# A change to a kernel

A Trainium2 kernel in raw Bass. Each change is traced through the code before it is run; then its result is given, and at the end why.

## The inputs

From the reference program:

~~~python
D_MODEL = 1024
BATCH = 1
SEQ = 256
DEPTH = 2
N_META = 16
BLOCK = 128
PAD = BLOCK - N_META
ROPE_THETA = 10000.0
NORM_EPS = 1e-6
MASK_VALUE = -1e30
MLA_HEADS = 8
MLA_Q_LORA = 256
MLA_KV_LORA = 128
MLA_NOPE = 64
MLA_ROPE = 32
MLA_V = 64
MLA_QK = MLA_NOPE + MLA_ROPE
SB_HEADS = 8
SB_HEAD_DIM = 64
DIFF_HEADS = 4
DIFF_HEAD_DIM = 64
DIFF_V_DIM = 2 * DIFF_HEAD_DIM
N_BRANCHES = 3
MLA_OUT = MLA_HEADS * MLA_V
SB_OUT = SB_HEADS * SB_HEAD_DIM
DIFF_QK = DIFF_HEADS * 2 * DIFF_HEAD_DIM
DIFF_OUT = DIFF_HEADS * DIFF_V_DIM
BRANCH_WIDTH = MLA_OUT + SB_OUT + DIFF_OUT
D_FF = 4 * D_MODEL
IN_SIZES = (MLA_Q_LORA, MLA_KV_LORA, MLA_ROPE,
            SB_OUT, SB_OUT, SB_OUT,
            DIFF_QK, DIFF_QK, DIFF_OUT,
            N_BRANCHES * D_MODEL)
IN_COLS = sum(IN_SIZES)
MOBA_HEAD_DIM = 128
MOBA_HEADS = D_MODEL // (2 * MOBA_HEAD_DIM)
MOBA_BLOCK = 256
MOBA_TOPK = 3
MOBA_QBLOCK = 32
GLA_DV = 128
GLA_HEADS = D_MODEL // (2 * GLA_DV)
GLA_DK = GLA_DV // 2
def setup_inputs(seed=0):
    out = dict(first_inputs(seed))
    for name, value in second_inputs(seed + 1).items():
        if name != "x":
            out[name + "_2"] = value
    return out
def setup_inputs(seed=0):
    import zlib
    import numpy as np
    out = dict(_drawn_inputs(seed))
    spreads = {}
    factors = {'mla_cq_norm_g': 8.0,
     'mla_ckv_norm_g': 6.136,
     'mla_q_norm_g': 8.0,
     'mla_k_norm_g': 7.693,
     'diff_q_norm_g': 3.447,
     'diff_k_norm_g': 3.57,
     'diff_out_norm_g': 3.11,
     'gate_b': 6.011,
     'rpe_bias_2': 10.772,
     'ev_gk_b_2': 8.0,
     'ev_norm_2': 27.923,
     'od_a_log_2': 3.989,
     'od_norm_2': 34.313}
    for name, (base, spread) in spreads.items():
        noise = np.random.default_rng([zlib.crc32(name.encode()), seed]).standard_normal(out[name].shape)
        drawn = base * np.exp(spread * noise) if base else spread * noise
        out[name] = __import__('jax').numpy.asarray(drawn.astype(out[name].dtype))
    for name, factor in factors.items():
        out[name] = (out[name] * factor).astype(out[name].dtype)
    return out
~~~

## The kernel

This version passes the check below. Parts that the changes do not touch are left out, as marked.

~~~python
import math
from contextlib import contextmanager
import numpy as np
import concourse.bass as bass
from concourse import mybir
F32 = mybir.dt.float32
ALU = mybir.AluOpType
ACT = mybir.ActivationFunctionType
AX = mybir.AxisListType.X
P = 128
D = 1024
DC = D // P
SEQ = 256
META = 16
T = META + SEQ
DEPTH = 2
# ... lines 17 to 19 left out
TILES = [(0, META), (META, P), (META + P, P)]
# ... lines 21 to 29 left out
CH = 64
# ... lines 31 to 33 left out
FOUR, HALVES, MOST = (0, 1, 2, 3), (0, 0, 1, 1), (0, 0, 0, 1)
# ... lines 35 to 51 left out
    for t, (t0, n) in enumerate(TILES):
# ... lines 53 to 74 left out
def shape_constants():
# ... lines 76 to 117 left out
    first = 2 * len(HALVES[::2])
# ... lines 119 to 129 left out
    at, out = 0, {}
# ... lines 131 to 151 left out
def dense_parts():
    def wide(name, index, c0, n, rows=D, step=256, r0=0):
        return [(name, index, r0, rows, c0 + s * step, step) for s in range(n)]
    parts = []
    for L in range(DEPTH):
# ... lines 157 to 177 left out
DENSE = dense_parts()
# ... lines 179 to 184 left out
class Done:
    def __init__(self, nc, name, known):
        self.sem, self.n, self.known = nc.alloc_semaphore(name), 0, known.get(name, {})
        self.at, self.turns, self.loop = {}, {}, None
    def up(self, instruction, *what):
        instruction.then_inc(self.sem, 1)
        self.n += 1
        if what:
            self.at[what] = self.n
        return self.n
    def mark(self, *what):
        self.at[what] = self.n
    def of(self, *what):
        return self.known.get(what, 1)
# ... lines 199 to 205 left out
class Ring:
# ... lines 207 to 210 left out
    def landed(self, n):
        return self.ready[n % self.depth], 16 * (n // self.depth + 1)
def advance(steps, n):
    for _ in range(n):
        next(steps, None)
def run(steps):
    for _ in steps:
        pass
def take_turns(parts):
    while parts:
        parts = [p for p in parts if next(p, "end") != "end"]
def build(nc, io, out_ap, known):
    te, ve, ac, po, sp = nc.tensor, nc.vector, nc.scalar, nc.gpsimd, nc.sync
    sb = nc.alloc_sbuf_tensor
    PS = nc.alloc_psum_tensor("PS", [P, 8, 512], F32)
# ... lines 226 to 231 left out
    X, H = sb("X", [P, DC, T], F32), sb("H", [P, DC, T], F32)
# ... lines 233 to 235 left out
    ST = sb("ST", [P, 512], F32)
    EPSC = sb("EPSC", [P, 4], F32)
    ARENA_N = 19608
    AR = sb("AR", [P, ARENA_N], F32)
    WD, WM = sb("wdense", [P, 4, WSLOT], F32), sb("wmoe", [P, 6, WSLOT], F32)
# ... lines 241 to 243 left out
    dense = Ring(WD, 4, [nc.alloc_semaphore(f"dense_landed{s}") for s in range(4)])
    experts_landed = [[nc.alloc_semaphore(f"experts_landed{r}_{L}") for r in range(RING)] for L in range(DEPTH)]
# ... lines 246 to 253 left out
    POS = Done(nc, "po_done", known)
    dense_at = known.get("dense_at", {})
    bank_of = {}
    def flat(a, n, *dims):
        ap = a[:, 0:n]
        if len(dims) == 1:
            return ap.rearrange("p (a b) -> p a b", a=dims[0])
        if len(dims) == 2:
            return ap.rearrange("p (a b c) -> p a b c", a=dims[0], b=dims[1])
        return ap
    def area(at, *dims):
        n = int(np.prod(dims))
        assert at + n <= ARENA_N, (at, n)
        return flat(AR[:, at:at + n], n, *dims[:-1])
    def cst(name, parts=P):
        a, w = CONST_AT[name]
        return CST[0:parts, a:a + w]
# ... lines 271 to 279 left out
    def ps(*what):
        return PS[:, bank_of.get(what, 0), :]
    ident, ones = cst("ident"), cst("ones")
    ONE = EPSC[:, 2:3]
    S = SEQ
    X2, H2 = X[:, :, META:T], H[:, :, 0:S]
# ... lines 286 to 288 left out
    BR = area(0, 12, T)
    A0 = 12 * T
    SQX, LTMP = area(32 * T, DC, T), area(A0 + DC * T, 2, 64)
    WORK, CQ, KR = area(A0, 4800), area(A0 + 4800, 3, T), area(A0 + 4800 + 3 * T, 3, 32)
    A1 = A0 + 4800 + 3 * T + 96
    QTM, KTM, VTM = area(A1, 3, 8, 96), area(A1 + 2304, 3, 8, 96), area(A1 + 4608, 3, 8, 64)
    QT, KT = area(A1 + 6144, 8, T), area(A1 + 6144 + 8 * T, 8, T)
    SQK = flat(wm_flat, 8 * T, 8)
    SVT = flat(wm_flat[:, 8 * T:], 1536, 3, 8)
    A2 = A1 + 8 * T + 1536
    DQ, DK, DV = area(A2, 3, 8, 64), area(A2 + 1536, 3, 8, 64), area(A2 + 3072, 3, 4, 128)
    DQT, DKT = area(A2 + 4608, 4, T), area(A2 + 4608 + 4 * T, 4, T)
    ROPE_D = WM[:, ADA + 1:ADA + 3].rearrange("p s w -> p (s w)")
# ... lines 302 to 308 stand in the diff
    MIXED_AT += [wm_flat[:, (ADA + 2) * WSLOT + D + 512 * j:(ADA + 2) * WSLOT + D + 512 * j + 512] for j in range(2)]
    MIXED_AT += [AR[:, A1 + 4624 + 512 * j:A1 + 4624 + 512 * j + 512] for j in range(3)]
    MIXED = [[x.rearrange("p (k w) -> p k w", k=4) for x in MIXED_AT[4 * j:4 * j + 4]] for j in range(2)]
    FF_AT = [[j for j, d in enumerate(DENSE) if d[0] == "w_ff1" and d[1] == L][0] for L in range(DEPTH)]
    def quarters(n):
        w = WD[:, n % 4, :].rearrange("p (k w) -> p k w", k=DC)
        return [w[:, 4 * k:4 * k + 4, P * f:P * f + P] for k in range(2) for f in range(2)]
    def halves(L):
        lo = META if L == DEPTH - 1 else 0
# ... lines 318 to 325 stand in the diff
    def asked(L):
        return SEGS if L < DEPTH - 1 else SEGS[:2]
    def wide(L):
        return SW if L < DEPTH - 1 else SW - META
    def in_turn(*order):
        for steps, n in order:
            for _ in range(n):
                yield next(steps, None)
    def beside_sb(dq, dk, dv, rope_dq, rope_dk, gate, dqt, dkt):
# ... lines 335 to 342 left out
    def odd_order(ba, qkv, silu, qk, p0, p1, v0, v1, gate, gated, chunks, out):
        return in_turn((ba, 1), (qkv, 1), (ba, 1), (qkv, 1), (ba, 1), (qkv, 1), (ba, 1), (qkv, 2), (p0, 1), (p1, 1), (silu, 1), (p0, 1), (qkv, 1), (p0, 1),
                       (p1, 1), (silu, 1), (qkv, 1), (p1, 1), (qkv, 1), (silu, 1), (qkv, 1), (silu, 1), (qkv, 3),
                       (silu, 1), (qkv, 1), (silu, 1), (qkv, 3), (silu, 1), (qkv, 1), (silu, 1), (qk, 1), (qkv, 1), (qk, 1),
                       (qk, 1), (qk, 1), (qkv, 1), (qk, 1), (qk, 1), (qk, 1), (qkv, 1), (qk, 1), (qk, 1), (qk, 1),
                       (qkv, 1), (qk, 1), (qk, 1), (qkv, 1), (p0, 1), (p1, 1), (qkv, 1), (p0, 1), (p1, 1), (qkv, 1),
                       (p0, 1), (p1, 1), (silu, 1), (gate, 1), (silu, 1), (silu, 1),
                       (p0, 1), (p1, 1), (silu, 1), (gate, 1), (p0, 1), (p1, 1), (v0, 1),
                       (p0, 1), (p1, 1), (gate, 1), (p0, 1), (p1, 1), (v1, 1), (gate, 1),
                       (p0, 1), (p1, 1), (gate, 1), (p0, 1), (p1, 1), (gate, 1),
                       (p0, 1), (p1, 1), (gate, 1), (p0, 1), (p1, 1), (gate, 1),
                       (p0, 1), (p1, 1), (gated, 1), (p0, 1), (p1, 1), (gated, 1), (p0, 1), (chunks, 1), (p1, 1),
                       (chunks, 2), (out, 1), (chunks, 2), (out, 1), (chunks, 1), (out, 2), (chunks, 2), (out, 1), (chunks, 1), (out, 2),
                       (chunks, 2), (out, 1), (chunks, 1), (out, 5))
    F, RL = area(0, 32, T), area(32 * T, 8, T)
    SQF = area(0, DC, T)
    WA = [WORK[:, SW * j:SW * (j + 1)] for j in range(8)]
    PT0 = [WORK[:, 8 * SW + j * 656:8 * SW + j * 656 + T] for j in range(2)]
    PT1 = [WORK[:, 8 * SW + j * 656 + T:8 * SW + (j + 1) * 656] for j in range(2)]
    E_MIX, E_MQ, E_MK, E_MV = area(0, DC, S), area(2048, 4, S), area(3072, 4, S), area(4096, 2, 512)
    E_GQ, E_GK, E_GV, E_GG = area(5120, 2, S), area(5632, 2, S), area(6144, 2, 512), area(7168, 4, S)
    E_GL, E_RB, E_RPB, E_BIAS = area(8192, S), area(8448, 4, 512), area(10496, 4, P), area(11008, 4, 384)
    E_PB = [area(12544 + 384 * j, 384) for j in range(2)]
    E_PT = [area(8448 + 384 * j, 384) for j in range(4)]
    E_LG, E_BC, E_KE, E_QE, E_KN = [area(14080 + 512 * j, 2, S) for j in range(5)]
    E_DL, E_KNT, E_OG = area(16640, 2, 4), area(16648, 2, S), area(17160, 4, S)
    E_ATM, E_STA = area(18184, 4, 2, CH), area(18696, 2, P)
    skew = nc.dram_tensor("skew", (P, 4, 512), F32, kind="Internal").ap()
    O_MIX, O_GATE, O_KV, O_QC = area(0, DC, S), area(2048, 8, S), area(4096, 16, S), area(8192, 8, S)
    O_BA, O_BETA, O_GD, O_SP, O_EA = (area(10240, 2, 16), area(10272, 2, 8), area(10288, 2, 8), area(10304, 2, 8),
                                     area(10320, 8))
# ... lines 374 to 380 left out
    CHUNKS = [(0, 0), (0, 1), (1, 0), (1, 1)]
    HALF = [slice(0, CH), slice(CH, P)]
    O_Q, O_K, O_V = area(8192, 4, 8, CH), area(4096, 4, 8, CH), area(6144, 4, 8, CH)
    O_FOURS = [x[:, :, 4 * q:4 * q + 4, :] for x in (O_Q, O_K, O_V) for q in range(2)]
    O_HALVES = [area(4 * S * j, 4, 4, CH) for j in range(2)]
# ... lines 386 to 428 left out
    def summed(c):
# ... lines 430 to 450 left out
        before = done.n
# ... lines 452 to 458 left out
    def tensor_program():
        PE, VE, AC = PES[0], VES[0], ACS[0]
# ... lines 461 to 480 left out
        def take(k, w):
            n = uses[0]
            uses[0] += 1
            te.wait_ge(*dense.landed(n))
            return dense.slot(n, k, w)
        def used(n=None):
# ... lines 487 to 494 left out
        def feature_steps(what, src, kc, width, n_slots, readers, fresh=None, first=0):
# ... lines 496 to 538 left out
        def scores(*parts):
            banks = [bank(what, VE) for what, qT, kT in parts]
            segments = asked(parts[0][0][1])
            for t, (at, w) in segments:
                t0 = TILES[t][0]
# ... lines 544 to 566 left out
        def first_layer(L):
            lo = META if L == DEPTH - 1 else 0
            o = bank(("x square sums", L), AC)
            def add_x_square(c):
                if L == 0:
                    te.wait_ge(AC.sem, AC.of("x squared", c // 4))
                elif c % 2 == 0:
                    q = max(2, c // 2)
                    te.wait_ge(AC.sem, AC.of("ff2 squared", L - 1, q))
                return mm(o[:, 0:T], ones, SQX[:, c, :], start=c == 0, stop=c == DC - 1)
            def first_column(c):
                if L == 0:
                    te.wait_ge(VE.sem, VE.of("gx", c))
                else:
                    te.wait_ge(VE.sem, VE.of("ff2 gx", c))
# ... lines 582 to 613 left out
            te.wait_ge(AC.sem, AC.of("cq squared", L, 0))
            column_sums(("cq square sums", L, 0), [WORK[:, T * j:T * (j + 1)] for j in range(2)], T)
            advance(sb_qk, 1)
            te.wait_ge(AC.sem, AC.of("cq squared", L, 1))
# ... lines 618 to 730 left out
            te.wait_ge(AC.sem, AC.of("o squared", L))
# ... lines 732 to 741 left out
            def add_square(c):
                te.wait_ge(AC.sem, AC.of("x2 squared", L, c))
                return mm(squares[:, 0:T - lo], ones, SQF[:, c, 0:T - lo], start=c == 0, stop=c == DC - 1)
            for c, _ in enumerate(feature_steps(("attended", L), MG[:, :, lo:T], DC, T - lo, 4, lambda j: VE, ("merged", L))):
# ... lines 746 to 748 left out
            for q in range(2):
                o = bank(("c by rows", L, q), AC)
                for k in range(4):
                    m = mm(o[:, k * P:(k + 1) * P], CA[:, 4 * q + k:4 * q + k + 1].broadcast_to([P, P]), ident)
                PE.up(m, "c by rows", L, q)
# ... lines 754 to 756 left out
                for done, label in owed[b]:
                    te.wait_ge(done.sem, done.of(*label))
                owed[b] = []
            n0 = uses[0]
            assert n0 == FF_AT[L]
            t0, t1, width = halves(L)
            def seven_products(n, p, rows, sums, first, last, accumulated, *label):
                b11, b12, b21, b22 = quarters(n0 + n)
                m1, m2, m3, m4 = MIXED[n % 2]
                s1, s2, s4 = sums
                o = seven(p, width)
                a11, a12, a22 = rows[:, 0:4, t0], rows[:, 4:8, t0], rows[:, 4:8, t1]
                parts = ((1, b11, a11), (2, b21, a12), (4, m4, a22), (5, m1, s1), (7, m3, rows[:, 0:4, t1]), (6, m2, s2), (3, b22, s4))
                te.wait_ge(*dense.landed(n0 + n))
                for at, b, x in parts:
# ... lines 772 to 778 stand in the diff
                        if n == 0 and at < 3:
# ... lines 780 to 785 stand in the diff
                if n > 1:
                    te.wait_ge(VE.sem, VE.of("ff1 joined", L, n - 2))
                seven_products(n, n % 2, H, [x[:, 3, :, 0:width] for x in (S_ONE, S_TWO, S_FOUR)], True, True, False, "ff used", L, n)
            for n in range(16):
                i, r = n // 4, n % 4
# ... lines 791 to 797 stand in the diff
            te.wait_ge(VE.sem, VE.of("ff2 joined", L, 2))
            for b in (3, 4, 5):
                owed[b] = [(VE, ("ff2 ends", L))]
            turn[0] += (6 - turn[0]) % 8
        def layer_norm(what, x, steps, behind=1):
            o = bank((what, "sums"), VE)
            held.append(bank_of[(what, "sums")])
            def add_sum(c):
                te.wait_ge(VE.sem, VE.of(*x, c))
                return mm(o[:, 0:S], ones, X2[:, c, :], start=c == 0, stop=c == DC - 1)
            for c, _ in enumerate(steps):
# ... lines 809 to 815 left out
            for c in range(DC):
                te.wait_ge(AC.sem, AC.of(what, "squared", c))
                m = mm(o[:, 0:S], ones, LN_SQ[:, c, :], start=c == 0, stop=c == DC - 1)
            PE.up(m, what, "square sums")
        def norm_heads(what, n, scratch):
            for j in range(n):
                te.wait_ge(AC.sem, AC.of(*what, "squared", j))
# ... lines 823 to 826 left out
        def even_mixer():
# ... lines 828 to 830 left out
            for k in range(DC):
                te.wait_ge(VE.sem, VE.of("ff2 h", k))
                m = mm(o[0:16, 0:S], slot[:, k, :], H[:, k, 0:S], start=k == 0, stop=k == DC - 1)
            PE.up(m, "gl")
            used()
            run(feature_steps(("gq",), H, DC, S, 1, both))
            run(feature_steps(("gk",), H, DC, S, 1, both))
# ... lines 838 to 939 left out
            def mixed():
# ... lines 941 to 955 left out
        def odd_mixer():
# ... lines 957 to 989 left out
            def qk_norms():
                for j in range(4):
                    yield
                    te.wait_ge(AC.sem, AC.of("odd qk", "squared", j))
# ... lines 994 to 1096 left out
            def out():
                for n in range(4):
                    yield
                    te.wait_ge(AC.sem, AC.of("odd", "squared", n))
# ... lines 1101 to 1110 left out
        def moe_layer(L):
# ... lines 1112 to 1218 left out
            def gate_up(kind, slots, what, fresh=False):
                for g in range(2):
                    w = [slots(g, x).rearrange("p (k w) -> p k w", k=DC) for x in sorted(set(kind))]
                    for k in range(DC):
                        if fresh and g == 0 and k % 4 == 0:
                            te.wait_ge(AC.sem, AC.of("first x", L, k // 4))
# ... lines 1225 to 1337 left out
        def moe_end(L, turns, last_down):
            te.wait_ge(VE.sem, VE.of("last weights", L))
# ... lines 1340 to 1344 left out
            def last_sums():
                for c in range(DC):
                    if c == 0:
                        te.wait_ge(VE.sem, VE.of("last ye", L))
                    if c == 4:
                        te.wait_ge(AC.sem, AC.of("last ye", L))
# ... lines 1351 to 1356 left out
        for L in range(DEPTH):
# ... lines 1358 to 1361 left out
        PE, VE, AC = PES[1], VES[1], ACS[1]
# ... lines 1363 to 1365 left out
        PE, VE, AC = PES[2], VES[2], ACS[2]
        moe_end(1, turns, last_down)
    def vector_program():
        PE, VE, AC = PES[0], VES[0], ACS[0]
        def own():
            ve.wait_ge(VE.sem, VE.so_far())
# ... lines 1372 to 1374 left out
        def rms_apply(what, dst, src, n, width, gain):
            ve.wait_ge(AC.sem, AC.of(*what, "scale"))
# ... lines 1377 to 1396 left out
        def norm_rope(what, TMt, gain, d, nope, cos, sin, work, L):
# ... lines 1398 to 1401 left out
            ve.wait_ge(AC.sem, AC.of("rope squared", what, L))
            VE.up(ve.tensor_reduce(sc1, sq, AX, ALU.add), "rope sums", what, L)
            yield
            ve.wait_ge(AC.sem, AC.of("rope scale", what, L))
# ... lines 1406 to 1453 left out
        def first_layer(L):
# ... lines 1455 to 1459 left out
            ve.wait_ge(AC.sem, AC.of("x", L, "scale"))
# ... lines 1461 to 1489 left out
            ve.wait_ge(POS.sem, POS.of("mla zeroed", L))
# ... lines 1491 to 1549 left out
            for h in range(SB_H + 1):
# ... lines 1551 to 1568 left out
                if h == 0:
                    ve.wait_ge(POS.sem, POS.of("diff zeroed", L))
# ... lines 1571 to 1591 left out
            for h in range(DF_H + 1):
                if h < DF_H:
# ... lines 1594 to 1596 left out
                    s0, s1 = 20 * par + 6, 20 * par + 16
                    p1, p2 = WA[2 * par], WA[2 * par + 1]
                    own()
                    n = len(asked(L))
                    VE.up(ve.tensor_scalar(ST[:, s1:s1 + n], ST[:, s1:s1 + n], LAM[:, 5:6], None, ALU.mult))
                    for j, (t, (o, w)) in enumerate(asked(L)):
                        own()
                        VE.up(ve.tensor_scalar(p2[:, o:o + w], p2[:, o:o + w], ST[:, s1 + j:s1 + j + 1], None, ALU.mult))
                        own()
                        VE.up(ve.scalar_tensor_tensor(p1[:, o:o + w], p1[:, o:o + w], ST[:, s0 + j:s0 + j + 1], p2[:, o:o + w],
# ... lines 1607 to 1620 left out
            o4 = BR[:, 8:8 + DF_H, :]
            ve.wait_ge(AC.sem, AC.of("o scale", L))
            sq = WORK[:, 0:DF_H * T].rearrange("p (a b) -> p a b", a=DF_H)
            VE.up(ve.scalar_tensor_tensor(o4, o4, LAM[:, 6:7], sq, ALU.mult, ALU.mult), "o normed", L)
            run(merge)
            if L == 0:
                ve.wait_ge(AC.sem, AC.of("c sigmoid"))
                VE.up(ve.tensor_tensor(CA[:], CA[:], COLS[:, COL_AT["c_2"][0]:COL_AT["c_2"][0] + DC], ALU.mult), "c")
            t0, t1, width = halves(L)
# ... lines 1630 to 1643 stand in the diff
                VE.up(ve.tensor_tensor(s1, a21, a22, ALU.add))
                own()
                VE.up(ve.tensor_tensor(a21, a11, a21, ALU.subtract))
# ... lines 1647 to 1667 stand in the diff
                VE.up(ve.tensor_tensor(X[:, c, lo:T], X[:, c, lo:T], ps(*what)[:, 0:T - lo], ALU.add), *what)
                own()
                VE.up(ve.tensor_scalar(H[:, c, lo:T], X[:, c, lo:T], col("ln2_g", 8 * L + c), None, ALU.mult), "h2", L, c)
                if c in (4, 6):
                    mixed(c // 2 - 2)
            VE.mark("h2", L)
            own()
            sums(H, 3, "ff1 sums", L)
            ve.wait_ge(AC.sem, AC.of("c by rows", L, 1))
# ... lines 1677 to 1689 stand in the diff
                if r == 3:
# ... lines 1691 to 1698 stand in the diff
            ve.wait_ge(AC.sem, AC.of("x2", L, "scale"))
            for i in range(4):
                at = lambda a, w: slice(48 * L + 24 + 6 * i + a, 48 * L + 24 + 6 * i + a + w)
                for r in range(3):
                    if 4 * i + r + 18 < 32:
                        mixed(4 * i + r + 18)
# ... lines 1705 to 1720 stand in the diff
                        VE.up(ve.tensor_scalar(GX[:, c, :], X[:, c, :], col("ln1_g", DC + c), None, ALU.mult), "ff2 gx", c)
                    if L == DEPTH - 1:
                        VE.up(ve.tensor_scalar(H[:, c, 0:S], X[:, c, lo:T], MOD[:, 0, 8 + c:9 + c], MOD[:, 0, c:c + 1], ALU.mult, ALU.add), "ff2 h", c)
            VE.mark("ff2 ends", L)
            own()
        def norms_with_modulations():
            edges = (("mix", 0, 0, 3), ("ffn", 0, 1, 0), ("mix", 1, 1, 3))
            own()
            for e, (n, l, L, which) in enumerate(edges):
# ... lines 1730 to 1736 left out
            for n, k in (("mix", 16), ("ffn", 8)):
                for part in "gb":
                    a = cols(f"ln_{n}_{part}_2", 0, k)
                    VE.up(ve.tensor_scalar(a, a, ALPHA, None, ALU.mult))
        def layer_norm(what):
            ve.wait_ge(PE.sem, PE.of(what, "sums"))
            own()
            for c in range(DC):
                VE.up(ve.scalar_tensor_tensor(X2[:, c, :], ps(what, "sums")[:, 0:S], -1.0 / D, X2[:, c, :], ALU.mult, ALU.add),
                      what, "centred", c)
            VE.mark(what, "sums")
            ve.wait_ge(AC.sem, AC.of(what, "scale"))
            for c in range(DC):
                VE.up(ve.tensor_tensor(X2[:, c, :], X2[:, c, :], ST[:, 0:S], ALU.mult), what, "normed", c)
# ... lines 1751 to 1755 left out
        def norm_heads(what, fours):
            for j, (z, gain) in enumerate(fours):
                ve.wait_ge(AC.sem, AC.of(*what, "scale", j))
# ... lines 1759 to 1888 left out
        def odd_mixer():
# ... lines 1890 to 1893 left out
            fours, halves = O_FOURS, O_HALVES
# ... lines 1895 to 1936 left out
            def qk_norms():
                for j in range(4):
                    yield
                    yield
                    ve.wait_ge(AC.sem, AC.of("odd qk", "scale", j))
# ... lines 1942 to 2017 left out
            def chunks():
                decayed = odd_tiles(0)[1]
                for n, (t, u) in enumerate(CHUNKS):
# ... lines 2021 to 2031 left out
                    if n < 2:
                        t1, u1 = CHUNKS[n + 1]
                        last = odd_tiles(t1)[0].rearrange("q (h p) c -> q p h c", p=2)[:, :, :, CH * u1 + CH - 1:CH * u1 + CH]
# ... lines 2035 to 2039 left out
            def out():
                for n, (t, u) in enumerate(CHUNKS):
                    tok = slice(t * P + CH * u, t * P + CH * u + CH)
                    mixed, gate = [x.rearrange("q (h p) s -> q p h s", p=2)[:, :, :, tok] for x in (O_MIX, O_GATE)]
                    ve.wait_ge(AC.sem, AC.of("odd", "squared", n))
# ... lines 2045 to 2050 left out
                    ve.wait_ge(AC.sem, AC.of("odd", "scale", n))
# ... lines 2052 to 2241 left out
        def moe_end(L, last_weights):
            last_weights()
            VE.mark("last weights", L)
            ve.wait_ge(PE.sem, PE.of("last down", L, 0))
            VE.up(ve.tensor_copy(M_YE[0], PS[:, B_D[0], :]), "last ye", L)
            for c in range(DC):
                ve.wait_ge(PE.sem, PE.of("summed", L, c // 2))
# ... lines 2249 to 2258 left out
        for L in range(DEPTH):
            first_layer(L)
        for L, q in ((0, 4), (1, 1), (1, 4)):
# ... lines 2262 to 2266 left out
        PE, VE, AC = PES[1], VES[1], ACS[1]
# ... lines 2268 to 2270 left out
        PE, VE, AC = PES[2], VES[2], ACS[2]
        moe_end(1, last_weights)
    def scalar_program():
        PE, VE, AC = PES[0], VES[0], ACS[0]
        Copy, Exp, Ln, Square, Abs, Sigmoid = ACT.Copy, ACT.Exp, ACT.Ln, ACT.Square, ACT.Abs, ACT.Sigmoid
        def own():
            if AC.n:
                ac.wait_ge(AC.sem, AC.so_far())
        def act(dst, src, f, bias=0.0, scale=1.0):
            return ac.activation(dst, src, f, bias=bias, scale=scale)
# ... lines 2281 to 2283 left out
        def inverse_root(what, sums, width, n, power=-0.5):
# ... lines 2285 to 2303 left out
        def norm_rope(what, TMt, d, work, L, between=iter(())):
# ... lines 2305 to 2326 left out
        def first_layer(L):
# ... lines 2328 to 2340 left out
            ac.wait_ge(POS.sem, POS.of("mla zeroed", L))
# ... lines 2342 to 2400 left out
            for h in range(SB_H + 1):
                if h < SB_H:
# ... lines 2403 to 2406 left out
                    AC.up(act(e, e, Exp, scale=-1.0))
# ... lines 2408 to 2411 left out
                if h == 0:
                    ac.wait_ge(POS.sem, POS.of("diff zeroed", L))
# ... lines 2414 to 2416 left out
            def gates_opened(br, *parts):
                ac.wait_ge(VE.sem, VE.of("gate", L, 8 * br + 6))
                own()
                for c, n in parts:
# ... lines 2421 to 2440 left out
            AC.up(act(sq, BR[:, 8:8 + DF_H, :], Square), "o squared", L)
            for h in range(DF_H):
                what = ("o square sums", L, h)
                ac.wait_ge(PE.sem, PE.of(*what))
                AC.up(act(sq[:, h, :], ps(*what)[:, 0:T], Ln, EPSC[:, 0:1], 1.0 / P), *what)
            own()
            AC.up(act(sq, sq, Exp, scale=-0.5), "o scale", L)
            for c in range(DC):
                ac.wait_ge(VE.sem, VE.of("attended", L, c))
                AC.up(act(SQF[:, c, 0:T - lo], X[:, c, lo:T], Square), "x2 squared", L, c)
# ... lines 2451 to 2466 stand in the diff
                AC.up(act(LN_SQ[:, c, :], X2[:, c, :], Square), what, "squared", c)
            ac.wait_ge(PE.sem, PE.of(what, "square sums"))
            AC.up(act(ST[:, 0:S], ps(what, "square sums")[:, 0:S], Ln, EPSC[:, 1:2], 1.0 / D), what, "square sums")
            own()
            AC.up(act(ST[:, 0:S], ST[:, 0:S], Exp, scale=-0.5), what, "scale")
            for c in range(DC):
                ac.wait_ge(VE.sem, VE.of(what, "normed", c))
                AC.up(act(dst[:, c, :], X2[:, c, :], ACT.Identity, shift(c), gain(c)), *label, c)
        def modulated(e, *label):
            return (H2, lambda c: AFF[:, e, 0, c:c + 1], lambda c: AFF[:, e, 1, c:c + 1]) + label
        def norm_heads(what, fours, scratch, n, whole):
            for j, z in enumerate(fours):
                sq = scratch[j % 2]
                ac.wait_ge(VE.sem, VE.of(*whole(j)))
                AC.up(act(sq, z, Square), *what, "squared", j)
# ... lines 2482 to 2488 left out
                AC.up(act(sq, sq, Exp, scale=-0.5), *what, "scale", j)
        def even_mixer():
# ... lines 2491 to 2496 left out
            def moba():
                def exps(h):
                    p, s = E_PB[h % 2], 10 * (h % 2)
                    ac.wait_ge(VE.sem, VE.of("moba max", h))
                    for j, (o, n) in enumerate(((0, P), (P, 2 * P))):
                        AC.up(ac.activation(p[:, o:o + n], p[:, o:o + n], Exp, bias=ST[:, s + j:s + j + 1], scale=1.0,
                                            accum_out=ST[:, s + 2 + j:s + 3 + j]))
# ... lines 2504 to 2518 left out
            def gla():
# ... lines 2520 to 2527 left out
                last = E_BC.rearrange("p a (n c) -> p a n c", c=CH)[:, :, :, CH - 1]
# ... lines 2529 to 2560 left out
        def odd_mixer():
            fours, halves = O_FOURS, O_HALVES
# ... lines 2563 to 2672 left out
        def moe_layer(L):
# ... lines 2674 to 2683 left out
            ac.wait_ge(PE.sem, PE.of("first x", L, 0))
# ... lines 2685 to 2687 left out
            ac.wait_ge(PE.sem, PE.of("first x", L, 1))
# ... lines 2689 to 2711 left out
        def moe_end(L):
            ac.wait_ge(PE.sem, PE.of("last down", L, 1))
            AC.up(act(M_YE[1], PS[:, B_D[1], :], Copy), "last ye", L)
# ... lines 2715 to 2724 left out
        for j in range(2):
            ac.wait_ge(x_loads[j], 16)
            AC.up(act(SQX[:, 4 * j:4 * j + 4, :], X[:, 4 * j:4 * j + 4, :], Square), "x squared", j)
        ac.wait_ge(cols_load, 16)
        for L in range(DEPTH):
# ... lines 2730 to 2733 left out
        PE, VE, AC = PES[1], VES[1], ACS[1]
# ... lines 2735 to 2737 left out
        PE, VE, AC = PES[2], VES[2], ACS[2]
        moe_end(1)
    def gpsimd_program():
        PE, VE, AC = PES[0], VES[0], ACS[0]
        for L in range(DEPTH):
            if L:
                po.wait_ge(VE.sem, VE.of("ff2 ends", L - 1))
            po.wait_ge(PE.sem, PE.of("x square sums", L))
            POS.up(po.memset(QTM, 0.0))
            POS.up(po.memset(KTM, 0.0), "mla zeroed", L)
            po.wait_ge(PE.sem, PE.of("mla", L, MLA_H - 1, "out"))
            POS.up(po.memset(DQ, 0.0))
            POS.up(po.memset(DK, 0.0), "diff zeroed", L)
            for n in range(32):
                po.wait_ge(*dense.landed(FF_AT[L] + n))
                if n == 0:
                    po.wait_ge(VE.sem, VE.of("o normed", L))
                elif n == 1:
# ... lines 2756 to 2763 stand in the diff
        po.wait_ge(skew_stored, 16)
        for h in range(4):
            for o, n, c0 in ((255, P, 0), (127, 2 * P, P)):
                src = bass.AP(tensor=skew.tensor, offset=512 * h + o, ap=[[4 * 512 - 1, P], [1, n]])
                po.dma_start(E_BIAS[:, h, c0:c0 + n], src).then_inc(skew_loaded, 16)
        def moe_layer(L):
            PE, VE, AC = PES[L], VES[L], ACS[L]
            if L == 0:
                po.wait_ge(VE.sem, VE.of("even mix"))
            else:
                po.wait_ge(PE.sem, PE.of("odd o", 1, 1, 1))
            POS.up(po.memset(M_XT, 0.0), "tokens zeroed", L)
            for t in range(2):
                po.wait_ge(AC.sem, AC.of("ht", L, t, 1))
                po.dma_start(tokens[L][t * P:(t + 1) * P], M_HT[:, t, :]).then_inc(tokens_stored[L], 16)
            po.wait_ge(POS.sem, POS.of("tokens zeroed", L))
            po.wait_ge(tokens_stored[L], 32)
            def fetch(column):
                po.indirect_dma_start(M_XT, None, tokens[L],
                                      bass.IndirectOffsetOnAxis(M_IX[:, column:column + 1], 0), bounds_check=SEQ - 1,
                                      oob_is_err=False).then_inc(tokens_landed[L], 16)
            def numbers_made():
                po.wait_ge(numbered[L], 1)
                po.sem_clear(numbered[L])
            po.wait_ge(first_numbered[L], 1)
            fetch(1)
            with po.Fori(0, fetches(UNITS) - 1) as i:
                numbers_made()
                fetch(0)
            po.wait_ge(VE.sem, VE.of("turns", L))
            turns = po.value_load(NTI[0:1, L:L + 1], min_val=1, max_val=1 + NOV // 2)
            with po.Fori(0, turns) as i:
                numbers_made()
                fetch(0)
        for L in range(DEPTH):
            moe_layer(L)
    def sync_program():
        loads = [0]
        def load(count):
            for n in range(loads[0], loads[0] + count):
                if n >= dense.depth:
                    epoch, use = dense_at.get(n - dense.depth, (0, 1))
                    sp.wait_ge(PES[epoch].sem, use)
                rows, columns = DENSE[n][3], DENSE[n][5]
                size = rows // P * columns
                sp.dma_start(WD[:, n % dense.depth, 0:size], io["dense"][n, :, 0:size]).then_inc(dense.ready[n % dense.depth], 16)
            loads[0] += count
        def ada_load(L, i, first):
            for s in range(ADA):
                sp.dma_start(WM[:, s], io["ada"][L, 3 * (first + i) + s]).then_inc(ada_landed[s], 16)
        def tables():
            for j in range(2):
                sp.dma_start(X[:, 4 * j:4 * j + 4, :], io["xT"][:, 4 * j:4 * j + 4, :]).then_inc(x_loads[j], 16)
            load(2)
            sp.dma_start(CST[:, 2 * P:CONST_N], io["const"][:, 2 * P:]).then_inc(table_loads, 16)
            sp.dma_start(ROWS[:], io["rows"].partition_broadcast(P)).then_inc(table_loads, 16)
# ... lines 2820 to 2823 left out
        def first_layer(L):
# ... lines 2825 to 2828 left out
            for i in range(4):
# ... lines 2830 to 2834 left out
                else:
                    sp.wait_ge(VE.sem, VE.of("ff1 ada", L, i - 1))
                ada_load(L, i, 0)
            for i in range(4):
                load(4)
                if i == 0:
                    sp.wait_ge(VE.sem, VE.of("ff1 ends", L))
                else:
                    sp.wait_ge(VE.sem, VE.of("ff2 ada", L, i - 1))
# ... lines 2844 to 2848 left out
        def moe_layer(L, count, mixer_ends):
# ... lines 2850 to 2856 left out
            def used(which, x, label):
# ... lines 2858 to 2864 left out
            while n < len(LOADS):
# ... lines 2866 to 2874 left out
                if n >= RING:
                    w0, u0, x0 = LOADS[n - RING]
                    sp.wait_ge(PE.sem, used(w0, x0, ("unit", L, u0 + (w0 == 2))))
# ... lines 2878 to 2887 left out
            with sp.Fori(0, turns) as i:
                for j, (which, u, x) in enumerate(gate_up_loads(UNITS - 1, HALVES) + down_loads(UNITS - 2, HALVES)):
                    src = weights_at(L, entry(i * 4 + (4 * u + 2 * x)))[which]
                    sp.wait_ge(PE.sem, before[j] + per * i + (i >= 1) * max(0, used(which, x, ("more", L)) - per - before[j]))
# ... lines 2892 to 2897 left out
        for L in range(DEPTH):
# ... lines 2899 to 2902 left out
        sp.wait_ge(PES[1].sem, PES[1].of("last down", 0, 1))
# ... lines 2904 to 2922 left out
def kernel(**inputs):
# ... lines 2924 to 2948 left out
    _, known = program({})
    nc, _ = program(known)
# ... lines 2951 to 2953 left out
~~~

## The check

Each version is built for the chip and then run in the instruction-level simulator with its race detector on. The run must end, and the outputs must be finite and agree with the reference within bounds. A version can fail by a data race, a semaphore race, a deadlock, NaN or inf, wrong values, a read of memory that it has not written, or a refusal by the build. The simulator fills memory that was never written with NaN and refuses most reads of bytes that still belong to an earlier tile.

## Change 1, to the kernel above

~~~diff
--- before.py
+++ after.py
@@ -302,7 +302,7 @@
     A3 = A0 + 4800
     GATES = [flat(wm_flat[:, 2 * WSLOT:2 * WSLOT + 12 * T], 12 * T, 12), area(A3, 12, T)]
     MG, TM = area(A3 + 12 * T, DC, T), area(A3 + 20 * T, T)
-    GX, SCALED = area(A1 + 6160, DC, T), area(A3 + 18 * T + 96, 2, T)
+    GX = area(A1 + 6160, DC, T)
     S_ONE, S_TWO = area(32 * T + 8 * T, 4, 4, T // 2), area(A1 + 6160 + 8 * T, 4, 4, T // 2)
     S_FOUR = flat(wm_flat[:, ADA * WSLOT:], 8 * T, 4, 4)
     MIXED_AT = [wm_flat[:, ADA * WSLOT + 8 * T + 512 * j:ADA * WSLOT + 8 * T + 512 * j + 512] for j in range(3)]
@@ -318,8 +318,12 @@
         mid = (lo + T) // 2
         return slice(lo, mid), slice(mid, T), mid - lo
     def seven(p, width):
-        places = [(0, 0), (0, 1), (1, 2), (2, 0), (1, 0), (0, 2), (1, 1)]
+        places = [(0, 0), (0, 1), (2, 1), (2, 0), (1, 0), (0, 2), (1, 1)]
         return [PS[:, 3 * p + b, at * width:(at + 1) * width] for b, at in places]
+    def joined_at(n, width):
+        return flat(AR[:, 32 * T + n % 3 * 5 * (T // 2):], 5 * width, 5)
+    def added_at(L, width):
+        return flat(H.rearrange("p c t -> p (c t)"), 5 * width, 5) if L < DEPTH - 1 else joined_at(0, width)
     def gates(c, n=1):
         return GATES[c // 12][:, c % 12:c % 12 + n, :]
     BESIDE_MLA, BESIDE_SB, BESIDE_DF = (2, 1, 1, 1, 1, 1, 1, 1, 1), (4, 4, 4, 4, 4, 5, 4, 7, 6), (2, 2, 2, 1, 1)
@@ -772,7 +776,7 @@
                     if at == 4:
                         te.wait_ge(VE.sem, VE.of("mixed", L, n))
                     if at == 7:
-                        te.wait_ge(POS.sem, POS.of("mixed 3", L, n))
+                        te.wait_ge(POS.sem, POS.of("mixed", L, n))
                     if n == 0 and at == 5:
                         te.wait_ge(VE.sem, VE.of("ff1 sums", L))
                     for k in range(4):
@@ -780,6 +784,8 @@
                             te.wait_ge(VE.sem, VE.of("h2", L, 4 * (at - 1) + k))
                         begins = at in (1, 5, 4) or not accumulated
                         m = mm(o[at - 1], b[:, k, :], x[:, k, :], start=first and k == 0 and begins, stop=last and k == 3)
+                    if at == 1 and last:
+                        PE.up(m, *label, "first")
                 PE.up(m, *label)
                 dense_at[n0 + n] = (0, PE.n)
             for n in range(16):
@@ -791,7 +797,7 @@
                 if r == 0:
                     te.wait_ge(VE.sem, VE.of("ff1 joined", L, 14 + i) if i < 2 else VE.of("ff2 joined", L, i - 2))
                 if i == 0:
-                    te.wait_ge(VE.sem, VE.of("ff2 sums", L, r))
+                    te.wait_ge(POS.sem, POS.of("ff2 sums", L, r))
                 seven_products(16 + n, i % 2, F[:, 8 * r:8 * r + 8, :], [x[:, r, :, 0:width] for x in (S_ONE, S_TWO, S_FOUR)],
                                r == 0, r == 3, True, "ff used", L, 16 + n)
             uses[0] += 32
@@ -1630,14 +1636,12 @@
             def mixed(n):
                 b11, b12, b21, b22 = quarters(FF_AT[L] + n)
                 m1, m2, _, m4 = MIXED[n % 2]
-                ve.wait_ge(*dense.landed(FF_AT[L] + n))
+                ve.wait_ge(POS.sem, POS.of("mixed 1", L, n))
                 if n > 1:
                     ve.wait_ge(PE.sem, PE.of("ff used", L, n - 2))
-                VE.up(ve.tensor_tensor(m1, b12, b11, ALU.subtract))
-                own()
                 VE.up(ve.tensor_tensor(m2, b22, m1, ALU.subtract))
                 own()
-                VE.up(ve.tensor_tensor(m4, m2, b21, ALU.subtract), "mixed", L, n)
+                VE.up(ve.tensor_tensor(m4, b21, m2, ALU.subtract), "mixed", L, n)
             def sums(rows, at, *label):
                 a11, a12, a21, a22 = rows[:, 0:4, t0], rows[:, 4:8, t0], rows[:, 0:4, t1], rows[:, 4:8, t1]
                 s1, s2, s4 = [x[:, at, :, 0:width] for x in (S_ONE, S_TWO, S_FOUR)]
@@ -1647,21 +1651,19 @@
                 VE.up(ve.tensor_tensor(s2, s1, a11, ALU.subtract))
                 own()
                 VE.up(ve.tensor_tensor(s4, a12, s2, ALU.subtract), *label)
-            def joined(p, out, *label):
-                p1, p2, p3, p4, p5, p6, p7 = seven(p, width)
-                c11, c12, c21, c22 = out[:, 0, t0], out[:, 1, t0], out[:, 0, t1], out[:, 1, t1]
-                VE.up(ve.tensor_copy(c12, p1))
-                own()
-                VE.up(ve.tensor_tensor(c11, c12, p2, ALU.add))
-                VE.up(ve.tensor_tensor(c12, c12, p6, ALU.add))
-                own()
-                VE.up(ve.tensor_tensor(c21, c12, p7, ALU.add))
-                own()
-                VE.up(ve.tensor_tensor(c12, c12, p5, ALU.add))
-                VE.up(ve.tensor_tensor(c22, c21, p5, ALU.add))
-                own()
-                VE.up(ve.tensor_tensor(c12, c12, p3, ALU.add))
-                VE.up(ve.tensor_tensor(c21, c21, p4, ALU.subtract), *label)
+            def joined(p, z, *label):
+                ve.wait_ge(AC.sem, AC.of(*label, "first"))
+                twice = lambda x: x.unsqueeze(1).broadcast_to([P, 2, width])
+                pairs = lambda b, at: PS[:, 3 * p + b, at * width:(at + 2) * width].rearrange("p (a w) -> p a w", a=2)
+                _, _, _, _, p5, _, p7 = seven(p, width)
+                own()
+                VE.up(ve.tensor_tensor(z[:, 0:2, :], twice(z[:, 4, :]), pairs(0, 1), ALU.add))
+                own()
+                VE.up(ve.tensor_tensor(z[:, 2, :], z[:, 1, :], p7, ALU.add))
+                own()
+                VE.up(ve.tensor_tensor(z[:, 3:5, :], z[:, 1:3, :], twice(p5), ALU.add))
+                own()
+                VE.up(ve.tensor_tensor(z[:, 2:4, :], z[:, 2:4, :], pairs(2, 0), ALU.add), *label)
             for c in range(8):
                 what = ("attended", L, c)
                 ve.wait_ge(PE.sem, PE.of(*what))
@@ -1677,13 +1679,8 @@
             for n in range(16):
                 i, r = n // 4, n % 4
                 ve.wait_ge(PE.sem, PE.of("ff used", L, n))
-                if n > 3:
-                    ve.wait_ge(AC.sem, AC.of("ff1 squared", L, n - 4))
-                joined(n % 2, RL[:, 2 * r:2 * r + 2, :], "ff1 joined", L, n)
+                joined(n % 2, joined_at(n, width), "ff1 joined", L, n)
                 mixed(n + 2)
-                if r == 0 and i:
-                    ve.wait_ge(AC.sem, AC.of("ff1 squared", L, n - 1))
-                    sums(F[:, 8 * i - 8:8 * i, :], i - 1, "ff2 sums", L, i - 1)
                 at = lambda a, w: slice(i * 6 + 48 * L + a, i * 6 + 48 * L + a + w)
                 if r:
                     ada_part(r - 1, 16 * (8 * L + 1 + i), at)
@@ -1691,8 +1688,6 @@
                     VE.mark("ff1 ada", L, i)
                     ada_bias(at)
             VE.mark("ff1 ends", L)
-            ve.wait_ge(AC.sem, AC.of("ff1 squared", L, 15))
-            sums(F[:, 24:32, :], 3, "ff2 sums", L, 3)
             if L == DEPTH - 1:
                 VE.up(ve.tensor_scalar(MOD[:, 0, 8:16], MOD[:, 0, 8:16], 1.0, None, ALU.add))
             own()
@@ -1705,16 +1700,21 @@
                     ada_part(r, 16 * (8 * L + 5 + i), at)
                 VE.mark("ff2 ada", L, i)
                 ada_bias(at)
-                x = X[:, 2 * i:2 * i + 2, lo:T]
                 ve.wait_ge(PE.sem, PE.of("ff used", L, 16 + 4 * i + 3))
-                own()
-                joined(i % 2, SCALED, "ff2 joined", L, i)
+                z = added_at(L, width)
+                joined(i % 2, z, "ff2 joined", L, i)
                 if 4 * i + 3 + 18 < 32:
                     mixed(4 * i + 3 + 18)
                 own()
-                VE.up(ve.tensor_tensor(SCALED[:, :, lo:T], SCALED[:, :, lo:T], ST[:, 0:T - lo].unsqueeze(1).broadcast_to([P, 2, T - lo]), ALU.mult))
-                own()
-                VE.up(ve.tensor_tensor(x, x, SCALED[:, :, lo:T], ALU.add), "ff2 summed", L, i)
+                by_halves = lambda x: x.rearrange("p (a w) -> p a w", a=2)
+                scale = by_halves(ST[:, 0:T - lo])
+                parts = (z[:, 0:3:2, :], z[:, 3:5, :])
+                for y in parts:
+                    VE.up(ve.tensor_tensor(y, y, scale, ALU.mult))
+                own()
+                for j, y in enumerate(parts):
+                    x = by_halves(X[:, 2 * i + j, lo:T])
+                    VE.up(ve.tensor_tensor(x, x, y, ALU.add), "ff2 summed", L, i)
                 own()
                 for c in (2 * i, 2 * i + 1):
                     if L == 0:
@@ -2451,16 +2451,32 @@
             for q in range(2):
                 copy(("c by rows", L, q), CROW[:, 512 * q:512 * q + 512], ps("c by rows", L, q))
             inverse_root(("x2", L), ("x2 square sums", L), T - lo, D, -1.0)
+            t0, t1, width = halves(L)
+            def squared(n):
+                z, by_halves = joined_at(n, width), lambda x: x.rearrange("p (a w) -> p a w", a=2)
+                ac.wait_ge(VE.sem, VE.of("ff1 joined", L, n))
+                AC.up(act(z, z, ACT.Relu))
+                own()
+                AC.up(act(by_halves(F[:, 2 * n, lo:T]), z[:, 0:3:2, :], Square))
+                AC.up(act(by_halves(F[:, 2 * n + 1, lo:T]), z[:, 3:5, :], Square), "ff1 squared", L, n)
             for n in range(16):
-                r = RL[:, 2 * (n % 4):2 * (n % 4) + 2, lo:T]
-                ac.wait_ge(VE.sem, VE.of("ff1 joined", L, n))
-                AC.up(act(r, r, ACT.Relu))
-                own()
-                AC.up(act(F[:, 2 * n:2 * n + 2, lo:T], r, Square), "ff1 squared", L, n)
+                ac.wait_ge(PE.sem, PE.of("ff used", L, n, "first"))
+                own()
+                AC.up(act(joined_at(n, width)[:, 4, :], seven(n % 2, width)[0], Copy), "ff1 joined", L, n, "first")
+                if n:
+                    squared(n - 1)
+            squared(15)
+            for i in range(4):
+                ac.wait_ge(PE.sem, PE.of("ff used", L, 16 + 4 * i + 3, "first"))
+                if i:
+                    ac.wait_ge(VE.sem, VE.of("ff2 summed", L, i - 1))
+                own()
+                AC.up(act(added_at(L, width)[:, 4, :], seven(i % 2, width)[0], Copy), "ff2 joined", L, i, "first")
+                if i and L < DEPTH - 1:
+                    AC.up(act(SQX[:, 2 * i - 2:2 * i, :], X[:, 2 * i - 2:2 * i, :], Square), "ff2 squared", L, i - 1)
             if L < DEPTH - 1:
-                for i in range(4):
-                    ac.wait_ge(VE.sem, VE.of("ff2 summed", L, i))
-                    AC.up(act(SQX[:, 2 * i:2 * i + 2, :], X[:, 2 * i:2 * i + 2, :], Square), "ff2 squared", L, i)
+                ac.wait_ge(VE.sem, VE.of("ff2 summed", L, 3))
+                AC.up(act(SQX[:, 6:8, :], X[:, 6:8, :], Square), "ff2 squared", L, 3)
         def layer_norm(what, dst, gain, shift, *label):
             for c in range(DC):
                 ac.wait_ge(VE.sem, VE.of(what, "centred", c))
@@ -2756,8 +2772,22 @@
                     po.wait_ge(VE.sem, VE.of("attended", L, 4))
                 else:
                     po.wait_ge(PE.sem, PE.of("ff used", L, n - 2))
-                b12, b22 = quarters(FF_AT[L] + n)[1::2]
-                POS.up(po.tensor_tensor(MIXED[n % 2][2], b22, b12, ALU.subtract), "mixed 3", L, n)
+                b11, b12, b21, b22 = quarters(FF_AT[L] + n)
+                POS.up(po.tensor_tensor(MIXED[n % 2][0], b12, b11, ALU.subtract), "mixed 1", L, n)
+                POS.up(po.tensor_tensor(MIXED[n % 2][2], b22, b12, ALU.subtract), "mixed", L, n)
+                if n in (5, 9, 13, 17):
+                    i = (n - 5) // 4
+                    t0, t1, width = halves(L)
+                    rows = F[:, 8 * i:8 * i + 8, :]
+                    a11, a12, a21, a22 = rows[:, 0:4, t0], rows[:, 4:8, t0], rows[:, 0:4, t1], rows[:, 4:8, t1]
+                    s1, s2, s4 = [x[:, i, :, 0:width] for x in (S_ONE, S_TWO, S_FOUR)]
+                    po.wait_ge(AC.sem, AC.of("ff1 squared", L, 4 * i + 3))
+                    POS.up(po.tensor_tensor(s1, a21, a22, ALU.add))
+                    po.wait_ge(POS.sem, POS.n)
+                    POS.up(po.tensor_tensor(a21, a11, a21, ALU.subtract))
+                    POS.up(po.tensor_tensor(s2, s1, a11, ALU.subtract))
+                    po.wait_ge(POS.sem, POS.n)
+                    POS.up(po.tensor_tensor(s4, a12, s2, ALU.subtract), "ff2 sums", L, i)
         po.wait_ge(VE.sem, VE.of("even rb", 2))
         po.wait_ge(AC.sem, AC.of("even rb", 3))
         po.dma_start(skew, E_RB).then_inc(skew_stored, 16)
~~~

### Trace

1. Hunks in order.
- H1: `SCALED` is removed.
- H2: `seven` moves p3 from (bank 1, at 2) to (bank 2, at 1). New `joined_at` is three AR slots from 32*T. New `added_at` is H for L=0 and slot 0 for L=1.
- H3: the PE label becomes POS "mixed".
- H4: PE increments `"first"` after the last matmul of product 1.
- H5: PE waits on POS "ff2 sums" in place of VE.
- H6: m1 leaves VE, VE waits on POS "mixed 1", and m4 changes sign.
- H7: `joined` is rewritten onto z[5,width] and waits on AC "first".
- H8, H9: VE loses its waits on "ff1 squared" and the ff2 `sums`.
- H10: the ff2 scale and add work on z.
- H11: ScalarE copies p1 out of PSUM into z[4] and runs `squared(n-1)` one trip late.
- H12: GpSimd makes m1, m3 and the ff2 sums at n=5,9,13,17.

2. Geometry. T=272 and width is 136 for L=0, 128 for L=1. Set p uses banks 3p..3p+2:
- bank 3p: p1, p2, p6 at columns 0, w, 2w
- bank 3p+1: p5, p7
- bank 3p+2: p4, p3

3w=408 fits 512. `joined_at` slots start at 8704, 9384 and 10064, each 680 long, ending at 10744. `S_ONE` starts at 40*T=10880, so the slots stop short of it. SQX occupies 8704..10880.

3. Arithmetic of `joined`.
- z0=p1+p2=c11 and z1=p1+p6.
- z2=z1+p7.
- z3=z1+p5 and z4=z2+p5=c22, written after z4's copy of p1 was consumed.
- `pairs(2, 0)` is (p4, p3): z2+=p4 and z3+=p3=c12.
- The old c21 subtracted p4. m4 is now `b21 - m2`, so adding is right.

`z[:, 0:3:2]` is (c11, c21), row 2n by token halves. `z[:, 3:5]` is (c12, c22), row 2n+1. Each instruction has one PSUM input. The values agree with the old form.

4. Accumulation flags in ff2. `begins = at in (1, 5, 4)`, and the issue order is 1, 2, 4, 5, 7, 6, 3. p1 opens bank 3p, p4 opens 3p+2 and p5 opens 3p+1. p3 comes after p4 in disjoint columns and finds its bits clear, so the move keeps one start per bank.

5. The new PSUM reader: does ScalarE's copy of p1 meet TensorE in the same bank?
PE writes p1 and runs `if at == 1 and last: PE.up(m, *label, "first")`. In ff1 `last` is True on every n. ScalarE runs:
`ac.wait_ge(PE.sem, PE.of("ff used", L, n, "first"))`, `own()`, then `act(joined_at(n, width)[:, 4, :], seven(n % 2, width)[0], Copy)`.
The source is bank 3p, columns 0..135, all 128 partitions.

Trip n=0, L=0, p=0:
- After the increment PE goes to `at=2`, place (0,1): bank 0, columns 136..271, four matmuls.
- The only waits before these are `VE.of("h2", L, 4 + k)`. VE passed those increments before `ve.wait_ge(AC.sem, AC.of("c by rows", L, 1))`. They do not involve the copy.
- At 4, 5 and 7 PE waits on VE "mixed", VE "ff1 sums" and POS "mixed". None of these depends on AC "ff1 joined first". `mixed(0)` and `mixed(1)` are issued in the c loop, before any `joined`.
- `at=6`, place (0,2), writes bank 0 again, columns 272..407.

The copy is released exactly when PE begins writing p2, and no semaphore holds p2 or p6 behind the copy or the copy behind them.

Trip n=7, p=1: the same with bank 3. PE's wait "ff1 joined" 5 covers copy 5 only. VE "mixed" 7 follows `joined(5)`, which again covers copy 5 only. Trip n=15 is alike. In ff2 at r=3, p2 and p6 accumulate into the bank after "first".

The Trainium skill's page "PSUM — Partial Sum Buffer" states that a TensorE write and a ScalarE read on one bank × quadrant collide even at disjoint columns, and that guarding goes by bank, not address. In the old code the only reader waited for the whole label. The conflict is unordered on every trip.

6. ScalarE against VectorE in bank 3p. VE `joined` waits on AC "first" before reading `pairs(0, 1)`. Copy n+2 follows PE "first" n+2, which follows "ff1 joined" n. That pair is ordered both ways.

7. Slot reuse after the removal of `AC.of("ff1 squared", L, n - 4)`. Copy n writes slot n%3. `squared(n-3)` ran in trip n-2 on the same engine, and `own()` precedes the copy. VE writes z0..3 after AC "first" n, which lies behind that `own()`.
Relu in `squared(n-1)` works on slot (n-1)%3, away from the copy's slot. All five rows of z are written before Relu reads them, so no unwritten bytes are read.

8. m1 on GpSimd.
- Its write at n≥2 follows `PE.of("ff used", L, n - 2)`. PE's at=4 of n-2 waited on VE "mixed" n-2, so VE's read of the older m1 is done.
- For n=0 the wait is "o normed" and for n=1 it is "attended" 4. Whether these cover the earlier users of `MIXED[..][0]` depends on lines left out.
- PE reads m1 at at=5 after VE "mixed" n, which followed POS "mixed 1".
- `dense.landed` reaches VE through GpSimd's wait.
- GpSimd reads of WD are finished before `dense_at`, since PE waits on POS "mixed" at at=7.

9. GpSimd sums and possible deadlock.
At n=5, GpSimd waits on "ff1 squared" 3. That runs after copy 4, which needs PE "first" 4. PE n=3 needs POS "mixed" 3 and PE n=4 needs "joined" 2, both available. `joined(3)` comes before `mixed(5)` on VE, and "mixed 1" 5 is posted before the wait.
At n=17 the wait is on "squared" 15, which needs `joined(15)`, which follows `mixed(16)`. POS 16 precedes it. PE 16+3 waits on "ff2 sums" 3, posted at n=17. No cycle appears.

Inside the block, s1 reads a21 and then `po.wait_ge(POS.sem, POS.n)` precedes the overwrite. s4 waits likewise. GpSimd writes index i of S_ONE, S_TWO and S_FOUR. Index 3 is read by ff1 through n=15, and the n=17 write follows "ff used" 15. All operands are SBUF.

10. `added_at`.
- L=0: H[0:680] is last read by PE in ff1. The copy follows "first" of slot 19, later in PE's matmul order.
- Copy i waits on "ff2 summed" i-1, which is marked on the j=1 add. The VE count covers both adds.
- SQX writes overlap the joined slots, but come after `squared(15)` and `own()`.
- L=1: z is slot 0, last used by n=15, and `own()` orders it. H is written by "ff2 h" and is separate.

11. Weighing. The only fault found is step 5: ScalarE reads p1 in bank 0 or 3 while TensorE writes p2 and p6 into the same bank with nothing ordering them. It is structurally present on every trip and first met at L=0, n=0. Arithmetic, flags, slots and liveness close. The n=0 and n=1 writes of m1 remain undecided on omitted lines and would be of the same class. The forecast is a data race by PSUM bank conflict.

Verdict before the run: it fails with a data race (chance of passing: 10 in 100).

### Result

The version failed with a data race.

~~~text
PsumBankConflict: PSUM bank conflict (core 0): Activation READ(PS) and the earlier PE WRITE(PS) both use PSUM bank 0, partitions 0-31, and nothing orders them: the earlier instruction is PE instruction #1247 and engine Activation is only synchronized with PE instructions through #1243.
Prior Instruction I-1676 :  PE Matmult wait:S[ve_done0]>=408 out=[dt.float32@PS_set+136:[[4096, 128], [1, 136]]] in=[dt.float32@H_set+1904:[[2176, 128], [1, 136]], dt.float32@wdense_set+5888:[[8192, 128], [1, 128]]] start_tensor_calc=False stop_tensor_calc=True tile_size=(128, 128) tile_position=(0, 0) 
Current Instruction I-18290 : ACT Activation wait:S[ac_done0]>=209 out=[dt.float32@AR_set+9248:[[19608, 128], [1, 136]]] in=[dt.float32@PS_set:[[4096, 128], [1, 136]], 0, 1, 0] func=ActivationFunctionType.Copy  update:S[ac_done0]++1
~~~

## Trying a fix

Step 5 found this. PE instruction #1247 writes `PS_set+136` from `H_set+1904` (7*272), p2's fourth matmul; Activation reads `PS_set` into `AR_set+9248` (8704+4*136), trip 0's copy, synchronized only through #1243, p1's last. "first" must follow p6, bank 3p's last write.

~~~diff
--- before.py
+++ after.py
@@ -785,5 +785,5 @@
                         begins = at in (1, 5, 4) or not accumulated
                         m = mm(o[at - 1], b[:, k, :], x[:, k, :], start=first and k == 0 and begins, stop=last and k == 3)
-                    if at == 1 and last:
+                    if at == 6 and last:
                         PE.up(m, *label, "first")
                 PE.up(m, *label)
~~~

After p6 only p3 remains, in bank 3p+2. PE returns to bank 3p behind `joined`, which waits on the copy, in both ff1 and ff2. The later release adds waits on "mixed" n: GpSimd at n=5 needs copy 4, hence "mixed" 4, posted already; n=9, 13 and 17 close alike. The increment count is unchanged. What remains is a hidden fault in the m1 writes at n=0 and n=1 or elsewhere. Chance of passing: 83 in 100.

The patched version passed the check.

The run confirms that moving the "first" increment behind p6 cures the fault: copy and p6 are now ordered in ff1 and ff2 alike, by one line, and the build and values hold. The patched version was not run on a chip. It gives up the overlap of the copy with products 2, 4, 5, 7 and 6, leaving p3 of the same trip and the next trip's products, which go to the other set's banks, free to run beside it; the rest of the change stands. The m1 writes at n=0 and n=1 raised nothing, though no run tested that hunk alone.

## Why change 1 failed

The rule is the one on the Trainium skill's page "PSUM — Partial Sum Buffer": two engines in one bank and quadrant need ordering, even at disjoint columns. Before the change p1, p2 and p6 already shared a bank, but their reader waited on `PE.of("ff used", L, n)`, after all seven products. A chip can be harmed too: that page reports `PSUM_COLLISION` and mostly wrong reads for overlapping accesses (not run here).

The trace in hindsight. Step 5 decided it: it placed the copy and p2 in bank 0 with nothing ordering them. Step 8 left the m1 writes at n=0 and n=1 open on left-out lines. The patched version moves only one increment in the tensor program and keeps those writes, and the check raises nothing there. It also keeps the arithmetic, slots and GpSimd sums of steps 3, 7, 9 and 10. The trace named no second fault, and none showed.

To carry over. When a change adds an early signal so that a second engine can read one product out of PSUM, list every matmul issued after the signal and the bank each one writes. Every one that writes the reader's bank in a quadrant that the reader touches must be ordered against the read, whatever the columns: the signal follows it, or it waits for the read to finish.
